# A change to a kernel

A Trainium2 kernel in Tile. Each change is traced through the code before it is run; then its result is given, and at the end why.

## The inputs

From the reference program:

~~~python
D_MODEL = 2048
BATCH = 1
SEQ = 512
DEPTH = 2
CHUNK = 64
N_MIXERS = 2
Q_BLOCK = 128
MLA_HEADS = 16
QK_NOPE = 128
QK_ROPE = 64
V_HEAD = 128
Q_LORA = 512
KV_LORA = 512
ROPE_THETA = 10000.0
MLA_QK = QK_NOPE + QK_ROPE
MLA_WIDTH = MLA_HEADS * V_HEAD
MLA_IN = Q_LORA + KV_LORA + QK_ROPE + MLA_WIDTH
ML_HEADS = 8
ML_QK = 128
ML_V = 256
ML_QK_WIDTH = ML_HEADS * ML_QK
ML_WIDTH = ML_HEADS * ML_V
CONV_W = 4
ML_IN = 2 * ML_QK_WIDTH + 2 * ML_WIDTH + 2 * ML_HEADS + ML_WIDTH
ALPHA = (2 * DEPTH) ** 0.25
BETA = (8 * DEPTH) ** -0.25
EPS = 1e-6
kernel_name = 'hybrid_mla_mlstm_deepnorm'
_drawn_inputs = setup_inputs
def setup_inputs(seed: int = 0) -> dict:
    key = jax.random.key(seed)
    ks = jax.random.split(key, 20)
    n_a = (DEPTH + N_MIXERS - 1) // N_MIXERS
    n_b = DEPTH // N_MIXERS
    def nrm(k, shape, scale):
        return jax.random.normal(k, shape, jnp.float32) * scale
    x = nrm(ks[0], (BATCH, SEQ, D_MODEL), 1.0)
    offsets = jax.random.randint(ks[1], (BATCH, 1), 0, 4096, dtype=jnp.int32)
    positions = offsets + jnp.arange(SEQ, dtype=jnp.int32)[None, :]
    mla_w_in = nrm(ks[2], (n_a, D_MODEL, MLA_IN), D_MODEL ** -0.5)
    mla_q_norm = 1.0 + nrm(ks[3], (n_a, Q_LORA), 0.02)
    mla_w_qb = nrm(ks[4], (n_a, Q_LORA, MLA_HEADS * MLA_QK), Q_LORA ** -0.5)
    mla_kv_norm = 1.0 + nrm(ks[5], (n_a, KV_LORA), 0.02)
    mla_w_kvb = nrm(ks[6], (n_a, KV_LORA, MLA_HEADS * (QK_NOPE + V_HEAD)), KV_LORA ** -0.5)
    mla_w_out = nrm(ks[7], (n_a, MLA_WIDTH, D_MODEL), BETA * MLA_WIDTH ** -0.5)
    ml_w_in = nrm(ks[8], (n_b, D_MODEL, ML_IN), D_MODEL ** -0.5)
    ml_conv_w = nrm(ks[9], (n_b, CONV_W, 2 * ML_QK_WIDTH), CONV_W ** -0.5)
    ml_conv_b = nrm(ks[10], (n_b, 2 * ML_QK_WIDTH), 0.02)
    i_bias = nrm(ks[11], (n_b, ML_HEADS), 0.1)
    f_bias = jnp.linspace(3.0, 6.0, ML_HEADS, dtype=jnp.float32)[None, :] + nrm(ks[12], (n_b, ML_HEADS), 0.1)
    ml_gate_b = jnp.concatenate([i_bias, f_bias], axis=-1)
    ml_head_norm = 1.0 + nrm(ks[13], (n_b, ML_WIDTH), 0.02)
    ml_w_out = nrm(ks[14], (n_b, ML_WIDTH, D_MODEL), BETA * ML_WIDTH ** -0.5)
    ln_w = 1.0 + nrm(ks[15], (DEPTH, D_MODEL), 0.02)
    ln_b = nrm(ks[16], (DEPTH, D_MODEL), 0.02)
    return {'x': x, 'positions': positions,
            'mla_w_in': mla_w_in, 'mla_q_norm': mla_q_norm, 'mla_w_qb': mla_w_qb,
            'mla_kv_norm': mla_kv_norm, 'mla_w_kvb': mla_w_kvb, 'mla_w_out': mla_w_out,
            'ml_w_in': ml_w_in, 'ml_conv_w': ml_conv_w, 'ml_conv_b': ml_conv_b,
            'ml_gate_b': ml_gate_b, 'ml_head_norm': ml_head_norm, 'ml_w_out': ml_w_out,
            'ln_w': ln_w, 'ln_b': ln_b}
def setup_inputs(seed=0):
    import zlib
    import numpy as np
    out = dict(_drawn_inputs(seed))
    spreads = {}
    factors = {'mla_q_norm': 8.0, 'mla_kv_norm': 8.0, 'ml_conv_b': 8.0, 'ml_head_norm': 8.0}
    for name, (base, spread) in spreads.items():
        noise = np.random.default_rng([zlib.crc32(name.encode()), seed]).standard_normal(out[name].shape)
        drawn = base * np.exp(spread * noise) if base else spread * noise
        out[name] = __import__('jax').numpy.asarray(drawn.astype(out[name].dtype))
    for name, factor in factors.items():
        out[name] = (out[name] * factor).astype(out[name].dtype)
    return out
~~~

## The kernel

This version passes the check below.

~~~python
import math
from contextlib import ExitStack
import concourse.bass as bass
import concourse.tile as tile
from concourse import mybir
from concourse._compat import with_exitstack
from concourse.masks import make_identity
F32 = mybir.dt.float32
F32R = mybir.dt.float32r
I32 = mybir.dt.int32
AF = mybir.ActivationFunctionType
ALU = mybir.AluOpType
AX = mybir.AxisListType
P = 128
D_MODEL = 2048
SEQ = 512
KT = D_MODEL // P
NTB = SEQ // P
EPS = 1e-6
ALPHA = 4.0 ** 0.25
H0 = 16
NOPE = 128
ROPE = 64
LORA = 512
QK = NOPE + ROPE
Z0 = 2 * LORA + ROPE
H1 = 8
DK = 128
DV = 256
O_K = H1 * DK
O_V = 2 * H1 * DK
O_O = O_V + H1 * DV
O_G = O_O + H1 * DV
O_Z = O_G + 2 * H1
N_H, N_V, N_T, N_E, N_E2 = 56, 12, 14, 3, 3
N_RAW, N_HL = 2, 3
MAGIC = 12582912.0
TWO_PI = 2.0 * math.pi
def _pieces(value, bits):
    out = []
    for b in bits:
        e = math.floor(math.log2(value)) - b + 1
        p = math.floor(value / 2.0 ** e) * 2.0 ** e
        out.append(p)
        value -= p
    return out + [value]
class Task:
    def __init__(self, gen, ready):
        self.gen, self.ready, self.done = gen, ready, False
class Ahead:
    def __init__(self, makers, ahead):
        self.makers, self.ahead, self.items = makers, ahead, []
    def __len__(self):
        return len(self.makers)
    def __getitem__(self, i):
        while len(self.items) < min(i + 1 + self.ahead, len(self.makers)):
            self.items.append(self.makers[len(self.items)]())
        return self.items[i]
class Kern:
    def __init__(self, ctx, tc):
        self.tc, self.nc = tc, tc.nc
        pool = lambda name, **kw: ctx.enter_context(tc.tile_pool(name=name, bufs=1, **kw))
        self.const = pool("const")
        self.wp = pool("wp")
        self.sb = pool("sb")
        self.psp = pool("psp", space=bass.MemoryType.PSUM)
        self.dram = pool("dram", space=bass.MemoryType.DRAM)
        self.n = 0
        self.clk = 0.0
        self.width = 2
        self.queue, self.active = [], []
    def add(self, gen, delay=0.0):
        t = Task(gen, self.clk + delay)
        self.queue.append(t)
        return t
    def _run(self, t):
        try:
            t.ready = next(t.gen) + self.clk
        except StopIteration:
            t.done = True
            self.active.remove(t)
    def tick(self):
        while True:
            while self.queue and len(self.active) < self.width and self.queue[0].ready <= self.clk:
                self.active.append(self.queue.pop(0))
            due = [t for t in self.active if t.ready <= self.clk]
            if not due:
                return
            self._run(min(due, key=lambda t: t.ready))
    def finish(self, t):
        while not t.done:
            if t not in self.active and len(self.active) < self.width:
                self.active.append(self.queue.pop(0))
                continue
            self._run(t if t in self.active else self.active[0])
    def name(self, s):
        self.n += 1
        return f"{s}{self.n}"
    def h(self, dt=F32):
        return self.sb.tile([P, SEQ], dt, tag="h", bufs=N_H, name=self.name("h"))
    def v(self, dt=F32):
        return self.sb.tile([P, 516], dt, tag="v", bufs=N_V, name=self.name("v"))
    def t(self, dt=F32):
        return self.sb.tile([P, SEQ], dt, tag="t", bufs=N_T, name=self.name("t"))
    def e(self, dt=F32):
        return self.sb.tile([P, SEQ], dt, tag="e", bufs=N_E, name=self.name("e"))
    def e2(self):
        return self.sb.tile([P, 256], F32, tag="e2", bufs=N_E2, name=self.name("e2"))
    def acc(self):
        return self.psp.tile([P, SEQ], F32, tag="acc", bufs=4, name=self.name("acc"))
    def ps(self):
        return self.psp.tile([P, SEQ], F32, tag="ps", bufs=4, name=self.name("ps"))
    def small(self, w=1, bufs=8):
        return self.const.tile([P, w], F32, tag=f"s{w}", bufs=bufs, name=self.name("s"))
    def split(self, src, hi, lo):
        self.nc.scalar.copy(hi, src)
        self.nc.vector.tensor_tensor(lo, src, hi.bitcast(F32), op=ALU.subtract)
    def weights(self, src):
        shape = list(src.shape)
        n = math.prod(shape[1:])
        raw = self.wp.tile([P, 1024], F32, tag="raw", bufs=N_RAW, name=self.name("raw"))
        hi = self.wp.tile([P, 1024], F32R, tag="whi", bufs=N_HL, name=self.name("whi"))
        lo = self.wp.tile([P, 1024], F32R, tag="wlo", bufs=N_HL, name=self.name("wlo"))
        if len(shape) == 3:
            view = lambda a: a[:, :n].rearrange("p (k c) -> p k c", k=shape[1])
            self.nc.sync.dma_start(view(raw), src)
        else:
            view = lambda a: a[:, :n].rearrange("p (k h c) -> p k h c", k=shape[1], h=shape[2])
            r = view(raw)
            for k in range(shape[1]):
                self.nc.sync.dma_start(r[:, k], src[:, k])
        self.split(raw[:, :n], hi[:, :n], lo[:, :n])
        return view(hi), view(lo)
    def mm(self, out, lhsT, rhs, start, stop):
        self.nc.tensor.matmul(out, lhsT, rhs, start=start, stop=stop)
        self.clk += math.prod(rhs.shape[1:]) / 2400.0
    def mm3(self, out, a, b, start, stop):
        self.mm(out, a[0], b[0], start, False)
        self.mm(out, a[0], b[1], False, False)
        self.mm(out, a[1], b[0], False, stop)
    def gemm_b(self, w, row0, col0, x, ncol=2, kts=4):
        nk = len(x)
        out = [self.acc() for _ in range(ncol)]
        for k0 in range(0, nk, kts):
            src = w[row0 + k0 * P : row0 + (k0 + kts) * P, col0 : col0 + ncol * P]
            wh, wl = self.weights(src.rearrange("(k p) c -> p k c", p=P))
            for j in range(ncol):
                js = slice(j * P, (j + 1) * P)
                for k in range(kts):
                    kk = k0 + k
                    self.mm3(out[j], (wh[:, k, js], wl[:, k, js]), x[kk], kk == 0, kk == nk - 1)
                    if k % 2:
                        self.tick()
        return out
    def gemm_a(self, w, col0, x, toks, last=1):
        nk = len(x)
        out = {tb: self.acc() for tb in toks}
        units = []
        for k0 in range(0, nk, 2):
            src = w[k0 * P : (k0 + 2) * P, col0 : col0 + 512]
            wh, wl = self.weights(src.rearrange("(k p) c -> p k c", p=P))
            units += [(k0 + k, x[k0 + k], (wh[:, k], wl[:, k])) for k in range(2)]
            if nk - 2 * last <= k0 < nk - 2:
                continue
            for i, tb in enumerate(toks):
                s = slice(tb * P, (tb + 1) * P)
                for kk, (xh, xl), wk in units:
                    self.mm3(out[tb], (xh[:, s], xl[:, s]), wk, kk == 0, kk == nk - 1)
                self.tick()
            units = []
        return out
    def rsqrt_small(self, a, w=1):
        nc = self.nc
        y = self.small(w)
        nc.gpsimd.tensor_tensor(y, a, self.mhalf[:, :w], op=ALU.pow)
        return self.newton(y, a, self.small(w), nc.vector)
    def newton(self, y, a, t, eng):
        eng.tensor_tensor(t, y, y, op=ALU.mult)
        eng.tensor_tensor(t, t, a, op=ALU.mult)
        eng.tensor_scalar(t, t, -0.5, 1.5, ALU.mult, ALU.add)
        eng.tensor_tensor(y, y, t, op=ALU.mult)
        return y
    def constants(self):
        nc = self.nc
        c = self.const
        self.ident = c.tile([P, P], F32, name="ident")
        make_identity(nc, self.ident)
        self.ones = c.tile([P, P], F32, name="ones")
        nc.gpsimd.memset(self.ones, 1.0)
        self.mhalf = c.tile([P, 4], F32, name="mhalf")
        nc.gpsimd.memset(self.mhalf, -0.5)
        self.half_pi = c.tile([P, 1], F32, name="half_pi")
        nc.gpsimd.memset(self.half_pi, math.pi / 2)
        warm = c.tile([P, 1], F32, name="warm")
        nc.scalar.copy(warm, self.half_pi)
    def params(self, rope_c, q_norm, kv_norm, conv_w, conv_b, head_norm, gate_b, ln_w, ln_b):
        nc = self.nc
        c = self.const
        self.rope_c = c.tile([P, 2], F32, name="rope_c")
        nc.gpsimd.dma_start(self.rope_c, rope_c)
        rows = self.e()
        loads = [(conv_w[0].rearrange("j (c p) -> (j c) p", p=P), 64), (conv_b[0].rearrange("(c p) -> c p", p=P), 16),
                 (head_norm[0].rearrange("(c p) -> c p", p=P), 16), (ln_w[0].rearrange("(c p) -> c p", p=P), 16),
                 (ln_b[0].rearrange("(c p) -> c p", p=P), 16)]
        r0 = 0
        for src, n in loads:
            nc.gpsimd.dma_start(rows[r0 : r0 + n, 0:P], src)
            r0 += n
        nc.gpsimd.dma_start(rows[0:4, P : 2 * P], q_norm[0].rearrange("(c p) -> c p", p=P))
        nc.gpsimd.dma_start(rows[4:8, P : 2 * P], kv_norm[0].rearrange("(c p) -> c p", p=P))
        tp = self.ps()
        nc.tensor.transpose(tp[:, 0:P], rows[:, 0:P], self.ident)
        nc.tensor.transpose(tp[:, P : P + 8], rows[0:8, P : 2 * P], self.ident[0:8, 0:8])
        par = c.tile([P, P + 8], F32, name="par")
        nc.vector.tensor_copy(par, tp[:, : P + 8])
        self.conv_w = lambda j, ct: par[:, j * 16 + ct : j * 16 + ct + 1]
        self.conv_b = lambda ct: par[:, 64 + ct : 65 + ct]
        self.head_norm = lambda vt: par[:, 80 + vt : 81 + vt]
        self.lnw0 = lambda kt: par[:, 96 + kt : 97 + kt]
        self.lnb0 = lambda kt: par[:, 112 + kt : 113 + kt]
        self.q_norm = lambda j: par[:, 128 + j : 129 + j]
        self.kv_norm = lambda j: par[:, 132 + j : 133 + j]
        self.gate_b = c.tile([P, 1], F32, name="gate_b")
        nc.gpsimd.dma_start(self.gate_b[64:72, :], gate_b[0, 0:H1].rearrange("(h o) -> h o", o=1))
        nc.gpsimd.dma_start(self.gate_b[96:104, :], gate_b[0, H1 : 2 * H1].rearrange("(h o) -> h o", o=1))
    def rope_tables(self, positions):
        nc, V = self.nc, self.nc.vector
        pi = self.e(I32)
        nc.gpsimd.dma_start(pi, positions[0:1, :].broadcast_to([P, SEQ]))
        x, q, cos, sin = self.e(), self.e(), self.v()[:, :SEQ], self.v()[:, :SEQ]
        V.tensor_copy(x, pi)
        V.tensor_scalar(x, x, self.rope_c[:, 0:1], None, ALU.mult)
        big = _pieces(TWO_PI * 4096.0, (12, 12))
        two = _pieces(TWO_PI, (12, 12))
        q1 = self.e()
        def rounded(out, scale):
            V.tensor_scalar(out, x, scale, MAGIC, ALU.mult, ALU.add)
            V.tensor_scalar(out, out, MAGIC, None, ALU.subtract)
        def less(k, c):
            V.scalar_tensor_tensor(x, k, -c, x, op0=ALU.mult, op1=ALU.add)
        rounded(q1, 1.0 / (TWO_PI * 4096.0))
        less(q1, big[0])
        less(q1, big[1])
        rounded(q, 1.0 / TWO_PI)
        for c in two:
            less(q, c)
        less(q1, big[2])
        V.tensor_scalar(x, x, 3.1415925, -3.1415925, ALU.min, ALU.max)
        nc.scalar.activation(sin, x, AF.Sin, scale=self.rope_c[:, 1:2])
        V.scalar_tensor_tensor(q, x, -1.0, x, op0=ALU.mult, op1=ALU.max)
        nc.scalar.activation(cos, q, AF.Sin, bias=self.half_pi[:, 0:1], scale=-1.0)
        self.cos, self.sin = cos, sin
    def rope(self, src, n):
        nc = self.nc
        a, b, s = self.e(), self.e(), self.e()
        nc.vector.tensor_tensor(b[:n], src, self.sin[:n], op=ALU.mult)
        for r in range(0, n, 32):
            nc.gpsimd.dma_start(s[r ^ 32 : (r ^ 32) + 32], b[r : r + 32])
        nc.vector.tensor_tensor(a[:n], src, self.cos[:n], op=ALU.mult)
        nc.vector.tensor_tensor(a[:n], a[:n], s[:n], op=ALU.add)
        return a
    def load_x(self, x):
        nc = self.nc
        def get(kt):
            st = self.t()
            s3 = st.rearrange("p (b c) -> p b c", c=P)
            nc.scalar.dma_start(s3, x[0, :, kt * P : (kt + 1) * P].rearrange("(b p) c -> p b c", p=P))
            tp = self.ps()
            for tb in range(NTB):
                nc.tensor.transpose(tp[:, tb * P : (tb + 1) * P], s3[:, tb], self.ident)
            hi, lo = self.h(F32R), self.h(F32R)
            self.split(tp, hi, lo)
            return hi, lo
        return get
    def rmsnorm_t(self, psums, w, alloc, out):
        nc = self.nc
        c = [self.t() for _ in range(4)]
        for j in range(4):
            nc.scalar.copy(c[j], psums[j])
        s = None
        for j in range(4):
            sq = self.e()
            nc.scalar.activation(sq, c[j], AF.Square)
            if s is not None:
                nc.vector.tensor_tensor(sq, sq, s, op=ALU.add)
            s = sq
        yield 6.0
        tot = self.ps()
        self.mm(tot, self.ones, s, True, True)
        a, y = self.e(), self.e()
        nc.vector.tensor_scalar(a, tot, 1.0 / LORA, EPS, ALU.mult, ALU.add)
        nc.scalar.sqrt(y, a)
        nc.vector.reciprocal(y, y)
        self.newton(y, a, self.e(), nc.vector)
        for j in range(4):
            nc.vector.scalar_tensor_tensor(c[j], c[j], w(j), y, op0=ALU.mult, op1=ALU.mult)
            hi, lo = alloc(), alloc()
            self.split(c[j], hi, lo)
            out.append((hi, lo))
    def silu_t(self, ps, out):
        nc = self.nc
        y = self.e()
        nc.scalar.activation(y, ps, AF.Exp, scale=-1.0)
        nc.vector.tensor_scalar(y, y, 1.0, None, ALU.add)
        nc.vector.reciprocal(y, y)
        nc.vector.tensor_tensor(out, ps, y, op=ALU.mult)
    def mla(self, x, positions, w_in, w_qb, w_kvb, load_params):
        nc = self.nc
        get = self.load_x(x)
        xT = []
        def lora(col0, first):
            ps = [self.acc() for _ in range(4)]
            for k0 in range(0, KT, 2):
                src = w_in[k0 * P : (k0 + 2) * P, col0 : col0 + LORA]
                wh, wl = self.weights(src.rearrange("(k p) c -> p k c", p=P))
                if first:
                    xT.append(get(k0))
                    xT.append(get(k0 + 1))
                steps = [(j, k) for j in range(4) for k in range(2)]
                if first and k0 < KT - 2:
                    steps.sort(key=lambda a: a[1])
                for j, k in steps:
                    js = slice(j * P, (j + 1) * P)
                    self.mm3(ps[j], (wh[:, k, js], wl[:, k, js]), xT[k0 + k], k0 + k == 0, k0 + k == KT - 1)
                self.tick()
            return ps
        ckv, cq = [], []
        c_ps = lora(LORA, True)
        load_params()
        norms = [self.add(self.rmsnorm_t(c_ps, self.kv_norm, lambda: self.v(F32R)[:, :SEQ], ckv))]
        c_ps = lora(0, False)
        norms.append(self.add(self.rmsnorm_t(c_ps, self.q_norm, lambda: self.h(F32R), cq)))
        self.rope_tables(positions)
        raw = self.wp.tile([P, 1024], F32, tag="raw", bufs=N_RAW, name="kr_raw")
        nc.sync.dma_start(raw.rearrange("p (k c) -> p k c", c=ROPE),
                          w_in[:, 2 * LORA : Z0].rearrange("(k p) c -> p k c", p=P))
        kr_ps = self.acc()
        r3 = raw.rearrange("p (k c) -> p k c", c=ROPE)
        for half in range(2):
            wt = self.wp.tile([P, 1024], F32R, tag="whi", bufs=N_HL, name=f"kr_w{half}")
            w3 = wt.rearrange("p (k c) -> p k c", c=P)
            src = r3[:, half * 8 : half * 8 + 8]
            self.split(src, w3[:, :, 0:ROPE], w3[:, :, ROPE:P])
            for k in range(8):
                kk = half * 8 + k
                self.mm(kr_ps, w3[:, k], xT[kk][0], kk == 0, False)
                self.mm(kr_ps, w3[:, k], xT[kk][1], False, kk == KT - 1)
        kr = self.e()
        nc.scalar.copy(kr[0:ROPE], kr_ps[ROPE:P])
        nc.vector.tensor_tensor(kr[0:ROPE], kr_ps[0:ROPE], kr[0:ROPE], op=ALU.add)
        krot = self.rope(kr[0:ROPE], ROPE)
        krh, krl = self.v(F32R)[:, :SEQ], self.v(F32R)[:, :SEQ]
        nc.scalar.copy(krh[0:ROPE], krot[0:ROPE])
        nc.scalar.copy(krh[ROPE:P], krot[0:ROPE])
        nc.vector.tensor_tensor(krl[0:ROPE], krot[0:ROPE], krh[0:ROPE].bitcast(F32), op=ALU.subtract)
        nc.vector.tensor_tensor(krl[ROPE:P], krot[0:ROPE], krh[0:ROPE].bitcast(F32), op=ALU.subtract)
        g = []
        for p in range(KT // 2):
            for ps in self.gemm_b(w_in, 0, Z0 + 256 * p, xT):
                sz = self.h()
                self.silu_t(ps, sz)
                g.append(sz)
        for t in norms:
            self.finish(t)
        qv = w_qb.rearrange("(k p) (h c) -> p k h c", p=P, c=QK)
        kv = w_kvb.rearrange("(k p) (h c) -> p k h c", p=P, c=2 * NOPE)
        for grp in range(H0 // 4):
            hs = slice(4 * grp, 4 * grp + 4)
            v_ps = [self.acc() for _ in range(NTB)]
            for k0 in range(0, 4, 2):
                wh, wl = self.weights(kv[:, k0 : k0 + 2, hs, NOPE:])
                for k in range(2):
                    ch, cl = ckv[k0 + k]
                    w2 = (wh[:, k].rearrange("p h c -> p (h c)"), wl[:, k].rearrange("p h c -> p (h c)"))
                    for tb in range(NTB):
                        s = slice(tb * P, (tb + 1) * P)
                        self.mm3(v_ps[tb], (ch[:, s], cl[:, s]), w2, k0 + k == 0, k0 + k == 3)
                        if tb % 2:
                            self.tick()
            vt = []
            for tb in range(NTB):
                hi, lo = self.h(F32R), self.h(F32R)
                self.split(v_ps[tb], hi, lo)
                vt.append((hi, lo))
            for pair in range(2):
                ps2 = slice(4 * grp + 2 * pair, 4 * grp + 2 * pair + 2)
                def project(view, c):
                    out = [self.acc() for _ in range(2)]
                    wh, wl = self.weights(view)
                    for j in range(2):
                        for k in range(4):
                            self.mm3(out[j], (wh[:, k, j], wl[:, k, j]), c[k], k == 0, k == 3)
                            if k % 2:
                                self.tick()
                    res = []
                    for j in range(2):
                        hi, lo = self.h(F32R), self.h(F32R)
                        self.split(out[j], hi, lo)
                        res.append((hi, lo))
                    return res
                kt = project(kv[:, :, ps2, 0:NOPE], ckv)
                qt = project(qv[:, :, ps2, 0:NOPE], cq)
                wh, wl = self.weights(qv[:, :, ps2, NOPE:QK])
                wh, wl = (w.rearrange("p k h c -> p k (h c)") for w in (wh, wl))
                r_ps = self.acc()
                for k in range(4):
                    self.mm3(r_ps, (wh[:, k], wl[:, k]), cq[k], k == 0, k == 3)
                self.tick()
                rot = self.rope(r_ps, P)
                qr = [self.h(F32R), self.h(F32R)]
                for j in range(2):
                    a, b = slice(64 * j, 64 * j + 64), slice(64 - 64 * j, 128 - 64 * j)
                    nc.scalar.copy(qr[j][a], rot[a])
                    nc.vector.tensor_tensor(qr[j][b], rot[a], qr[j][a].bitcast(F32), op=ALU.subtract)
                for j in range(2):
                    hh = 2 * pair + j
                    vs = [(hi[:, hh * P : (hh + 1) * P], lo[:, hh * P : (hh + 1) * P]) for hi, lo in vt]
                    i = 4 * grp + hh
                    g[i] = g[i], self.add(self.attend(qt[j], kt[j], qr[j], (krh, krl), vs, g[i]), 6.0)
        return g
    def attend(self, q, k, qr, kr, vs, g):
        nc = self.nc
        scale = QK ** -0.5
        big, mid, low = self.t(), self.t(), self.t()
        pt = [mid[:, 384:512], low[:, 0:256], mid[:, 0:384], big]
        for bi in range(NTB):
            n = (bi + 1) * P
            qs = slice(bi * P, (bi + 1) * P)
            s = self.ps()
            self.mm3(s[:, :n], (q[0][:, qs], q[1][:, qs]), (k[0][:, :n], k[1][:, :n]), True, False)
            self.mm(s[:, :n], qr[:, qs], kr[0][:, :n], False, False)
            self.mm(s[:, :n], qr[:, qs], kr[1][:, :n], False, True)
            nc.vector.memset(s[0:64, n - 64 : n], -3.0e38)
            m, b, tot, r = (self.small() for _ in range(4))
            nc.vector.tensor_reduce(m, s[:, :n], AX.X, ALU.max, negate=True)
            nc.vector.tensor_scalar(b, m, scale, None, ALU.mult)
            nc.scalar.activation(pt[bi], s[:, :n], AF.Exp, bias=b, scale=scale, accum_out=tot)
            nc.vector.reciprocal(r, tot)
            nc.vector.tensor_scalar(pt[bi], pt[bi], r, None, ALU.mult)
            yield 1.0 if bi < 3 else 4.5
        hi = [self.t(F32R) for _ in range(3)]
        lo = [self.t(F32R) for _ in range(3)]
        part = lambda a: [a[0], a[1][:, 0:384], a[2][:, 0:256], a[1][:, 384:512]]
        hi, lo = part(hi), part(lo)
        for kb in range(NTB):
            tp = self.ps()
            n = (NTB - kb) * P
            for bi in range(kb, NTB):
                nc.tensor.transpose(tp[:, (bi - kb) * P : (bi - kb + 1) * P], pt[bi][:, kb * P : (kb + 1) * P], self.ident)
                self.clk += 0.107
            self.split(tp[:, :n], hi[kb], lo[kb])
            yield 0.5 if kb < 3 else 3.0
        o = self.ps()
        for kb in range(NTB):
            self.mm3(o[:, kb * P :], vs[kb], (hi[kb], lo[kb]), kb == 0, kb == NTB - 1)
        nc.vector.tensor_tensor(g, o, g, op=ALU.mult)
    def out_proj(self, w_out, g, resid, finish):
        nc = self.nc
        r, tasks = {}, []
        stats = {tb: self.const.tile([P, 4, 6], F32, tag="bn", bufs=4, name=self.name("bn")) for tb in range(NTB)}
        blocks = [((0, 1, 2, 3), 0), ((0, 1, 2, 3), 1)] + [(p, c) for p in ((0, 1), (2, 3)) for c in (2, 3)]
        for toks, cb in blocks:
            for tb in toks:
                t = r[tb, cb] = self.t()
                resid(tb, cb, t)
            out = self.gemm_a(w_out, cb * 512, g, toks, 3 if toks[0] == 2 and cb == 3 else 1)
            for tb in toks:
                t = r[tb, cb]
                nc.vector.scalar_tensor_tensor(t, t, ALPHA, out[tb], op0=ALU.mult, op1=ALU.add)
                nc.vector.bn_stats(stats[tb][:, cb], t)
            if cb == 3:
                moments = {}
                for tb in toks:
                    mv, a = self.small(2, 4), self.small()
                    nc.vector.bn_aggr(mv, stats[tb])
                    nc.vector.tensor_scalar(a, mv[:, 1:2], EPS, None, ALU.add)
                    moments[tb] = mv[:, 0:1], self.rsqrt_small(a)
                tasks.append(self.add(finish(toks, r, moments)))
        return tasks
    def gates(self, w_in, x):
        nc = self.nc
        raw = self.wp.tile([P, 1024], F32, tag="raw", bufs=N_RAW, name="g_raw")
        r3 = raw[:, : KT * 16].rearrange("p (k c) -> p k c", c=16)
        nc.sync.dma_start(r3, w_in[:, O_G:O_Z].rearrange("(k p) c -> p k c", p=P))
        ps = self.acc()
        for half in range(2):
            wt = self.wp.tile([P, 1024], F32R, tag="whi", bufs=N_HL, name=f"g_w{half}")
            nc.gpsimd.memset(wt.bitcast(F32), 0.0)
            w4 = wt.rearrange("p (k a b c) -> p k a b c", a=2, b=2, c=32)
            src = r3[:, half * 8 : half * 8 + 8].rearrange("p k (b c) -> p k b c", c=H1)
            self.split(src, w4[:, :, 0, :, 0:H1], w4[:, :, 1, :, 0:H1])
            w3 = wt.rearrange("p (k c) -> p k c", c=P)
            for k in range(8):
                kk = half * 8 + k
                self.mm(ps, w3[:, k], x[kk][0], kk == 0, False)
                self.mm(ps, w3[:, k], x[kk][1], False, kk == KT - 1)
        return self.gate_rows(ps)
    def gate_rows(self, ps):
        nc, V = self.nc, self.nc.vector
        tmp, gi, lf = self.e(), self.h(), self.h()
        nc.scalar.activation(tmp[0:8], ps[64:72], AF.Identity, bias=self.gate_b[64:72])
        V.tensor_tensor(gi[0:8], ps[0:8], tmp[0:8], op=ALU.add)
        nc.scalar.activation(tmp[32:40], ps[96:104], AF.Identity, bias=self.gate_b[96:104])
        f = self.e()
        V.tensor_tensor(f[0:8], ps[32:40], tmp[32:40], op=ALU.add)
        a, s = self.e(), self.e()
        f, a, s, lf8, gi8 = f[0:8], a[0:8], s[0:8], lf[0:8], gi[0:8]
        V.scalar_tensor_tensor(a, f, -1.0, f, op0=ALU.mult, op1=ALU.min)
        nc.scalar.activation(a, a, AF.Exp)
        V.tensor_scalar(s, a, 2.0, None, ALU.add)
        V.reciprocal(s, s)
        V.tensor_tensor(s, s, a, op=ALU.mult)
        V.tensor_tensor(a, s, s, op=ALU.mult)
        V.tensor_scalar(lf8, a, 1.0 / 17, None, ALU.mult)
        for d in range(15, 1, -2):
            V.scalar_tensor_tensor(lf8, lf8, 1.0 / d, a, op0=ALU.add, op1=ALU.mult)
        V.scalar_tensor_tensor(s, lf8, 1.0, s, op0=ALU.add, op1=ALU.mult)
        V.tensor_scalar(f, f, 0.0, None, ALU.min)
        V.scalar_tensor_tensor(lf8, s, -2.0, f, op0=ALU.mult, op1=ALU.add)
        m, cum, one = self.h(), self.e(), self.e()
        m8, cum, one = m[0:8], cum[0:8], one[0:8]
        nc.gpsimd.memset(one, 1.0)
        V.tensor_tensor_scan(m8, lf8, gi8, 0.0, op0=ALU.add, op1=ALU.max)
        rows = self.h()
        nc.gpsimd.memset(rows[0:64], 0.0)
        nc.scalar.activation(rows[32:40], m8, AF.Exp, scale=-1.0)
        R = [self.h(F32R) for _ in range(3)]
        for a in R:
            nc.gpsimd.memset(a.bitcast(F32), 0.0)
        R = [R[0], R[1][:, 0:384], R[2][:, 0:256], R[1][:, 384:512]]
        for sb in range(NTB):
            n = SEQ - sb * P
            ts = slice(sb * P, SEQ)
            V.tensor_tensor_scan(cum[:, :n], one[:, :n], lf8[:, ts], 0.0, op0=ALU.mult, op1=ALU.add)
            V.tensor_tensor(rows[0:8, sb * P : (sb + 1) * P], gi8[:, sb * P : (sb + 1) * P], cum[:, 0:P], op=ALU.subtract)
            V.tensor_tensor(cum[:, :n], cum[:, :n], m8[:, ts], op=ALU.subtract)
            nc.scalar.copy(R[sb][0:8], cum[:, :n])
            V.tensor_tensor(R[sb][32:40], cum[:, :n], R[sb][0:8].bitcast(F32), op=ALU.subtract)
        self.R = R
        yield 30.0
        tp = self.ps()
        for sb in range(NTB):
            nc.tensor.transpose(tp[:, sb * 64 : (sb + 1) * 64], rows[0:64, sb * P : (sb + 1) * P], self.ident[0:64, 0:64])
        gt = self.h()
        V.tensor_copy(gt[:, 0:256], tp[:, 0:256])
        self.gt = gt[:, 0:256].rearrange("p (s c) -> p s c", c=64)
        sel = self.const.tile([P, 8], F32R, name="sel")
        nc.gpsimd.memset(sel.bitcast(F32), 0.0)
        nc.scalar.copy(sel[0:8], self.ident[0:8, 0:8])
        nc.scalar.copy(sel[32:40], self.ident[32:40, 32:40])
        self.sel = sel
    def conv_silu(self, ps, ct):
        nc, V = self.nc, self.nc.vector
        a, y = self.e(), self.e()
        V.tensor_scalar(a, ps, self.conv_w(3, ct), self.conv_b(ct), ALU.mult, ALU.add)
        for d in range(1, 4):
            V.scalar_tensor_tensor(a[:, d:], ps[:, : SEQ - d], self.conv_w(3 - d, ct), a[:, d:], op0=ALU.mult, op1=ALU.add)
        nc.scalar.activation(y, a, AF.Exp, scale=-1.0)
        V.tensor_scalar(y, y, 1.0, None, ALU.add)
        V.reciprocal(y, y)
        nc.gpsimd.tensor_tensor(a, a, y, op=ALU.mult)
        hi, lo = self.h(F32R), self.h(F32R)
        self.split(a, hi, lo)
        return hi, lo
    def gate_out(self, w_in, x, hd):
        nc, V = self.nc, self.nc.vector
        out = []
        o_ps = self.gemm_b(w_in, 0, O_O + hd * DV, x)
        eo = []
        for ps in o_ps:
            y = self.h()
            nc.scalar.activation(y, ps, AF.Exp, scale=-1.0)
            V.tensor_scalar(y, y, 1.0, None, ALU.add)
            eo.append(y)
        z_ps = self.gemm_b(w_in, 0, O_Z + hd * DV, x)
        for y, ps in zip(eo, z_ps):
            t = self.e()
            nc.scalar.activation(t, ps, AF.Exp, scale=-1.0)
            V.scalar_tensor_tensor(y, t, 1.0, y, op0=ALU.add, op1=ALU.mult)
            V.reciprocal(y, y)
            V.tensor_tensor(y, ps, y, op=ALU.mult)
            out.append(y)
        return out
    def cell(self, hd, q, k, vs, gate, gscr):
        nc, V = self.nc, self.nc.vector
        part = lambda a: [a[0], a[1][:, 0:384], a[2][:, 0:256], a[1][:, 384:512]]
        d = part([self.t() for _ in range(3)])
        hi = part([self.t(F32R) for _ in range(3)])
        lo = part([self.t(F32R) for _ in range(3)])
        sel = self.sel[0:64, hd : hd + 1].broadcast_to([64, P])
        for sb in range(NTB):
            n = SEQ - sb * P
            rb = self.ps()
            self.mm(rb[:, :n], sel, self.R[sb][0:64], True, True)
            nc.scalar.activation(d[sb], rb[:, :n], AF.Exp, bias=self.gt[:, sb, hd : hd + 1])
            nc.gpsimd.affine_select(out=d[sb][:, 0:P], in_=d[sb][:, 0:P], compare_op=ALU.is_ge, fill=0.0,
                                    base=0, pattern=[[1, P]], channel_multiplier=-1)
            s = self.ps()
            ss = slice(sb * P, (sb + 1) * P)
            self.mm3(s[:, :n], (k[0][:, ss], k[1][:, ss]), (q[0][:, sb * P :], q[1][:, sb * P :]), True, True)
            V.scalar_tensor_tensor(d[sb], s[:, :n], DK ** -0.5, d[sb], op0=ALU.mult, op1=ALU.mult)
            self.split(d[sb], hi[sb], lo[sb])
            yield 1.5 if sb < 3 else 3.0
        c0 = (hd % 2) * 258
        hn = {}
        def values(tb):
            hp = self.ps()
            for sb in range(tb + 1):
                blk = slice((tb - sb) * P, (tb - sb + 1) * P)
                sh, sl = hi[sb][:, blk], lo[sb][:, blk]
                vh, vl = vs[sb]
                self.mm(hp[:, 0:258], sh, vh[:, c0 : c0 + 258], sb == 0, False)
                self.mm(hp[:, 0:258], sl, vh[:, c0 : c0 + 258], False, False)
                self.mm(hp[:, 0:256], sh, vl[:, c0 : c0 + 256], False, sb == tb)
            rd, ss, a = self.small(), self.small(), self.small()
            V.tensor_copy(a, hp[:, 256:257])
            V.scalar_tensor_tensor(a, a, -1.0, a, op0=ALU.mult, op1=ALU.max)
            V.tensor_tensor(a, a, self.gt[:, tb, 32 + hd : 33 + hd], op=ALU.max)
            V.reciprocal(rd, a)
            t = hn[tb] = self.e2()
            nc.scalar.activation(t, hp[:, 0:DV], AF.Square, scale=rd, accum_out=ss)
            V.tensor_scalar(ss, ss, 1.0 / DV, EPS, ALU.mult, ALU.add)
            y = self.rsqrt_small(ss)
            V.tensor_tensor(y, y, rd, op=ALU.mult)
            V.tensor_scalar(t, hp[:, 0:DV], y, None, ALU.mult)
        def turn(tb):
            tp = self.ps()
            for j in range(2):
                nc.tensor.transpose(tp[:, j * P : (j + 1) * P], hn[tb][:, j * P : (j + 1) * P], self.ident)
                self.clk += 0.107
            ts = slice(tb * P, (tb + 1) * P)
            for j in range(2):
                V.scalar_tensor_tensor(gate[j][:, ts], tp[:, j * P : (j + 1) * P], self.head_norm(2 * hd + j),
                                       gate[j][:, ts], op0=ALU.mult, op1=ALU.mult)
        for tb in range(NTB):
            values(tb)
            yield 2.5
            if tb:
                turn(tb - 1)
        yield 3.0
        turn(NTB - 1)
        if gscr is not None:
            for i in range(2):
                nc.sync.dma_start(gscr[(2 * hd + i) * P : (2 * hd + i + 1) * P], gate[i])
    def v_block(self, w_in, x, pair, toks):
        out = self.gemm_a(w_in, O_V + pair * 512, x, toks)
        res = {}
        for tb in toks:
            hi, lo = self.v(F32R), self.v(F32R)
            self.nc.gpsimd.memset(hi.bitcast(F32), 1.0)
            view = lambda a: a.rearrange("p (h c) -> p h c", c=258)[:, :, 0:DV]
            self.split(out[tb].rearrange("p (h c) -> p h c", c=DV), view(hi), view(lo))
            res[tb] = (hi, lo)
        return res
    def mlstm(self, w_in, x, gscr, before):
        tasks = []
        for pair in range(H1 // 2):
            if pair == 0:
                vs = self.v_block(w_in, x, 0, (0, 1))
                self.finish(before)
                vs.update(self.v_block(w_in, x, 0, (2, 3)))
                rows = self.add(self.gates(w_in, x))
            else:
                vs = self.v_block(w_in, x, pair, (0, 1, 2, 3))
            gate = self.gate_out(w_in, x, 2 * pair)
            q_ps = self.gemm_b(w_in, 0, pair * 256, x)
            q = [self.conv_silu(q_ps[j], 2 * pair + j) for j in range(2)]
            k_ps = self.gemm_b(w_in, 0, O_K + pair * 256, x)
            k = [self.conv_silu(k_ps[j], 8 + 2 * pair + j) for j in range(2)]
            if pair == 0:
                self.finish(rows)
            for j in range(2):
                hd = 2 * pair + j
                if j:
                    gate = self.gate_out(w_in, x, hd)
                t = self.add(self.cell(hd, q[j], k[j], vs, gate, gscr if pair < 3 else None))
                tasks.append((t, gate))
        return tasks
@with_exitstack
def hybrid_trunk_kernel(ctx: ExitStack, tc: tile.TileContext, x, positions, mla_w_in, mla_q_norm, mla_w_qb, mla_kv_norm,
                        mla_w_kvb, mla_w_out, ml_w_in, ml_conv_w, ml_conv_b, ml_gate_b, ml_head_norm, ml_w_out,
                        ln_w, ln_b, rope_c, out):
    K = Kern(ctx, tc)
    nc = tc.nc
    K.constants()
    params = lambda: K.params(rope_c, mla_q_norm, mla_kv_norm, ml_conv_w, ml_conv_b, ml_head_norm, ml_gate_b, ln_w, ln_b)
    n1 = K.dram.tile([SEQ, D_MODEL], F32, name="n1")
    gscr = K.dram.tile([D_MODEL, SEQ], F32, name="gscr")
    rows = lambda a, tb, cb: a[tb * P : (tb + 1) * P, cb * 512 : (cb + 1) * 512]
    g = K.mla(x, positions, mla_w_in[0], mla_w_qb[0], mla_w_kvb[0], params)
    x1 = []
    def resid0(tb, cb, t):
        nc.scalar.dma_start(t, rows(x[0], tb, cb))
    def finish0(toks, r, moments):
        for tb in toks:
            for cb in range(4):
                t = r[tb, cb]
                nc.vector.tensor_scalar(t, t, moments[tb][0], moments[tb][1], ALU.subtract, ALU.mult)
                nc.gpsimd.dma_start(rows(n1, tb, cb), t)
        yield 5.0
        t0 = toks[0] * P
        for kt in range(KT):
            if toks[0] == 0:
                x1.append((K.h(F32R), K.h(F32R)))
            tp = K.ps()
            for i, tb in enumerate(toks):
                nc.tensor.transpose(tp[:, i * P : (i + 1) * P], r[tb, kt // 4][:, (kt % 4) * P : (kt % 4 + 1) * P], K.ident)
                K.clk += 0.107
            y = K.e2()
            nc.vector.tensor_scalar(y, tp[:, :256], K.lnw0(kt), K.lnb0(kt), ALU.mult, ALU.add)
            K.split(y, x1[kt][0][:, t0 : t0 + 256], x1[kt][1][:, t0 : t0 + 256])
            yield 0.8
    def g0(i):
        def f():
            t, task = g[i]
            K.finish(task)
            hi, lo = K.h(F32R), K.h(F32R)
            K.split(t, hi, lo)
            return hi, lo
        return f
    first, second = K.out_proj(mla_w_out[0], Ahead([g0(i) for i in range(H0)], 2), resid0, finish0)
    K.finish(first)
    cells = K.mlstm(ml_w_in[0], x1, gscr, second)
    def bcast(src, cb):
        t = K.h()
        nc.scalar.dma_start(t, src[0:1, cb * 512 : (cb + 1) * 512].broadcast_to([P, 512]))
        return t
    def g1(i):
        def f():
            task, gate = cells[i // 2]
            K.finish(task)
            hi, lo = K.h(F32R), K.h(F32R)
            t = gate[i % 2]
            if i < 12:
                t = K.wp.tile([P, 1024], F32, tag="raw", bufs=N_RAW, name=K.name("g_raw"))[:, :SEQ]
                nc.sync.dma_start(t, gscr[i * P : (i + 1) * P])
            K.split(t, hi, lo)
            return hi, lo
        return f
    ln0 = {}
    def resid1(tb, cb, t):
        nc.scalar.dma_start(t, rows(n1, tb, cb))
        if cb not in ln0:
            ln0[cb] = bcast(ln_w[0:1], cb), bcast(ln_b[0:1], cb)
        w, b = ln0[cb]
        nc.gpsimd.tensor_tensor(t, t, w, op=ALU.mult)
        nc.gpsimd.tensor_tensor(t, t, b, op=ALU.add)
    ln1 = {}
    def finish1(toks, r, moments):
        for tb in toks:
            for cb in range(4):
                if cb not in ln1:
                    ln1[cb] = bcast(ln_w[1:2], cb), bcast(ln_b[1:2], cb)
                w, b = ln1[cb]
                t = r[tb, cb]
                nc.vector.scalar_tensor_tensor(t, t, moments[tb][0], w, op0=ALU.subtract, op1=ALU.mult)
                nc.vector.scalar_tensor_tensor(t, t, moments[tb][1], b, op0=ALU.mult, op1=ALU.add)
                nc.sync.dma_start(rows(out[0], tb, cb), t)
                yield 2.0
    for t in K.out_proj(ml_w_out[0], Ahead([g1(i) for i in range(KT)], 2), resid1, finish1):
        K.finish(t)
_INS = ["x", "positions", "mla_w_in", "mla_q_norm", "mla_w_qb", "mla_kv_norm", "mla_w_kvb", "mla_w_out", "ml_w_in",
        "ml_conv_w", "ml_conv_b", "ml_gate_b", "ml_head_norm", "ml_w_out", "ln_w", "ln_b"]
def _rope_constants():
    import numpy as np
    p = np.arange(P)
    freq = 10000.0 ** (-2.0 * (p % 32) / ROPE)
    return np.stack([freq, np.where(p % 64 < 32, 1.0, -1.0)], axis=1).astype(np.float32)
def kernel(**inputs):
    import numpy as _np
    import concourse.bacc as _bacc
    from concourse.bass_utils import run_bass_kernel_spmd as _run
    nc = _bacc.Bacc("TRN2", target_bir_lowering=False, num_devices=1)
    arrays, args = {}, []
    given = [(name, _np.ascontiguousarray(inputs[name])) for name in _INS] + [("rope_c", _rope_constants())]
    for name, a in given:
        arrays[f"in_{name}_dram"] = a
        args.append(nc.dram_tensor(f"in_{name}_dram", a.shape, mybir.dt.from_np(a.dtype), kind="ExternalInput").ap())
    args.append(nc.dram_tensor("out_0_dram", (1, SEQ, D_MODEL), F32, kind="ExternalOutput").ap())
    with tile.TileContext(nc) as tc:
        hybrid_trunk_kernel(tc, *args)
    r = _run(nc, [arrays], core_ids=[0])
    return r.results[0]["out_0_dram"]
~~~

## The check

Each version is built for the chip and then run in the instruction-level simulator with its race detector on. The run must end, and the outputs must be finite and agree with the reference within bounds. A version can fail by a data race, a semaphore race, a deadlock, NaN or inf, wrong values, a read of memory that it has not written, or a refusal by the build. The simulator fills memory that was never written with NaN and refuses most reads of bytes that still belong to an earlier tile. Tile gives a tile its slot at its first write; tiles of one tag take their slots in the order in which the code first writes them, while other ready work may be reordered; a deadlock over slots is found when the kernel is built.

## Change 1, to the kernel above

~~~diff
--- before.py
+++ after.py
@@ -32,8 +32,8 @@
 O_O = O_V + H1 * DV
 O_G = O_O + H1 * DV
 O_Z = O_G + 2 * H1
-N_H, N_V, N_T, N_E, N_E2 = 56, 12, 14, 3, 3
-N_RAW, N_HL = 2, 3
+N_H, N_V, N_T, N_E, N_E2 = 54, 12, 14, 3, 3
+N_RAW, N_HL = 3, 3
 MAGIC = 12582912.0
 TWO_PI = 2.0 * math.pi
 def _pieces(value, bits):
~~~

### Trace

1. The diff has one hunk with two constants.
   - `N_H` goes from 56 to 54: two fewer slots of tag "h", [128, 512] fp32.
   - `N_RAW` goes from 2 to 3: one more slot of tag "raw", [128, 1024] fp32, used by `weights`, `kr_raw`, `g_raw` and `g1`.
   - PSUM tags, shapes and indices are unchanged.

2. Space. An "h" slot is 512·4 = 2048 bytes per partition, so 4096 bytes are given back. A "raw" slot is 1024·4 = 4096 bytes. The total is the same to the byte, so the build has the same space.

3. Does a third raw slot reorder anything? Raw is written by DMA and read by `split`. `g1` writes one raw tile and splits it at once. A deeper rotation holds no tile longer. Closed.

4. MLA start. `xT` holds 32 h tiles, `cq` 8 and `g` up to 16, so 56 in all. After p=6 the count is 32+8+14 = 54, which fits. At p=7 `g[14]` and `g[15]` need two more. Their `silu_t` reads `out`, whose matmuls, the last readers of `xT`, are already written, and none waits on `g[14]`. Slots of `xT[0]` come free first. Closed.

5. Attention groups. `cq` + `g` = 24, leaving 30. Each group has `vt` 8, each pair 10 (5 per head, last read at the bi=3 scores).
   - Group 0, pairs 0 and 1: 24+8+20 = 52, which fits.
   - Next `vt`: 60, so 6 must be free, hence both heads of pair 0 scored. Those tasks start 6 µs after being added, and pair 1 plus the V projection add about 23 µs of `clk`.
   - Next `kt`: 50+4 = 54, which fits. `qt` makes 58: one scored head suffices. `qr` makes 60: both are needed, about 23 µs after they were queued, and four score steps take roughly a tick each.
   
   Reads in `attend` wait for no later h tile. Closed.

6. First `out_proj`, the tight place. `g0` keeps 32 tiles until block ((2,3),3). `finish0` for tokens 0,1 adds 2 per `kt`. Block ((2,3),2) has 8·2 = 16 ticks of 1.28 µs. The first runs the normalisation and yields 5.0; ticks 5 to 16 run kt=0..11. That is 24 tiles, so 32+24 = 56: two beyond 54.

7. Is that a cycle? `x1[11]` is written before block ((2,3),3) in code order, but needs items 0 and 1, last read by that block's first chunk. Before, the overflow began at kt=12, inside that chunk, with its weights already split. Now the chunk's `self.nc.scalar.copy(hi, src)` comes after the blocked copy. A strict program order on the scalar engine would stop here, so the dependencies must be followed.

8. The chunk's needs:
   - Raw, whi and wlo slots, released by earlier matmuls of the same GEMM.
   - Two of four acc slots; the previous block holds only two.
   - `g0` items, all written.
   
   None needs `x1[11]`. Tags "ps" (4) and "e2" (3) may back up behind it, but the GEMM uses neither. The residual tiles of "t" (14 slots, 16 wanted) wait for the kt=0..3 transposes, which come before kt=11, and the matmuls do not read them. In this kernel first-write order binds only tiles of one tag; ready weight copies and matmuls may pass the blocked split. The chunk then frees 4 tiles, and the next chunks 4 each, against 4 wanted per chunk (kt=12..15). A wait, not a cycle.

9. mLSTM. `x1` 32, gate tiles 8 (4 stay), per pair gate 2, q 4, k 4, gate 2. Pair 0 peaks at about 48. By the next pair, the first head's cell has had 41 µs of GEMM and the second gets the V block, so the count returns toward 38. Closed.

10. Second `out_proj`. Items 32, `ln0` 8, `ln1` 8 make 48. While items are built, the last gates, `R`, `gt` and q/k add a dozen at most before `ln1` exists. It fits 54.

11. Weighing. No arithmetic, initialisation or operand changes, so values and races stay with Tile's own ordering. The riskiest access is the `K.split(y, x1[kt][0]...` at kt=11, which needs a slot freed by later code; it closes because the chunk's weight copies and `self.mm3(out[tb], ...)` do not depend on it and may go ahead. Forecast: the version passes, with a slot deadlock at build as the remaining risk.

Verdict before the run: it passes the check (chance of passing: 70 in 100).

### Result

The version passed the check.

## Why change 1 passed

A near version deadlocked:

~~~text
DeadlockException: Deadlock detected!
Tile v154_892 (needed by I-894, InstTensorCopy from kernel.py::355) is waiting for a slot of tag 'v' of pool 'sb' (bufs=10); all of that tag's slots are held by v120_648, v121_649, v122_653, v123_654, v124_658, v125_659, v126_663, v127_664, v146_821, v147_822.
Tile e175_974 (needed by I-975, InstTensorTensor from kernel.py::180) is waiting for a slot of tag 'e' of pool 'sb' (bufs=3); all of that tag's slots are held by e151_884, e173_969, e174_970.
[cut]
~~~

From that version to this one:

~~~diff
--- before.py
+++ after.py
@@ -33,8 +33,6 @@
 O_G = O_O + H1 * DV
 O_Z = O_G + 2 * H1
-N_H, N_V, N_T, N_E, N_E2 = 56, 12, 14, 3, 3
-N_RAW, N_HL = 2, 3
-N_V = 10
-N_RAW = 3
+N_H, N_V, N_T, N_E, N_E2 = 54, 12, 14, 3, 3
+N_RAW, N_HL = 3, 3
 MAGIC = 12582912.0
 TWO_PI = 2.0 * math.pi
~~~

Lowering `N_H` to 54 leaves the "h" tag short in three places.

- **Gates of `mla`:** 32 `xT` tiles, 8 `cq` and 16 `g` make 56. Only `g[14]` and `g[15]` wait, and their `silu_t` comes after the last `gemm_b` has read `xT`.
- **Attention:** the following group waits for `attend` score steps that are already written.
- **Tightest, first `out_proj`:** kt=11 in `finish0` brings 32+24 = 56. It waits for two tiles, the hi and lo of item 0, read last by the `self.mm3(out[tb], ...)` calls of the next block's first chunk. That chunk's weight copies need no "h" slot and may run ahead. At 56 slots the same wait already began at kt=12.

The third "raw" slot costs the 4096 bytes that two "h" slots return.

The near version kept 56 "h" slots but cut `N_V` to 10. There `v154` is `krh`, by the name counter. The holders are eight `ckv` tiles plus `cos` and `sin`, all read later. Unwritten, `krh` keeps `krot` (`e151`) alive. The second wait, `e175`, is likely Newton's scratch in the `cq` norm. Keeping 12 gives 8+2+2, an exact fit.

The deciding rule comes from the check's text and the message: a slot wait is fatal only if every holder's release depends on the waiter.

On a chip. No chip run of this version is shown, and a pass in the simulator leaves that open.

The trace in hindsight. Two details are false, and neither changes the verdict. Step 7 has kt=11 need items 0 and 1, but it lacks only two tiles, which are the hi and lo of item 0. Step 8 has the raw slots released by earlier matmuls, but `split` is the only reader of a raw tile, so earlier splits release them; only whi and wlo wait for matmuls. Step 8 decided it: it followed the kt=11 wait to the chunk that frees the slots and showed that this chunk does not need `x1[11]`. Recounts agree: 12 trips by tick 16, 23.04 µs for an attention pair plus the V projection, 48 tiles in the first mLSTM pair. Step 8 rests on the stated rule that ready work may be reordered; the pass settles that doubt for this build. The trace did not total tag "v", whose 12 slots are filled exactly; the change leaves that number alone. It named no second fault.

To carry over. When a change moves slots between pool tags, count the live tiles of each tag that shrinks at its fullest point, and for each overflow check whether the reads that free a slot depend on the tile that waits.
